# A change to a kernel

A Trainium2 kernel in raw Bass. Each change is traced through the code before it is run; then its result is given, and at the end why.

## The inputs

From the reference program:

~~~python
D_MODEL = 1024
BATCH = 1
SEQ = 512
DEPTH = 1
CTX_LEN = 256
GRID_W = 64
HEAD_DIM = 64
BRANCH_WIDTH = 512
N_BRANCH = 3
A_HEADS = 8
A_KV_HEADS = 2
WINDOW = 128
B_HEADS = 8
B_KV_HEADS = 2
C_HEADS = 4
C_DK = 128
C_DV = 128
CHUNK = 64
BLOCK = 128
D_FF = 2816
CONV_W = 3
ROPE_THETA = 10000.0
AXIS_ROPE_DIM = HEAD_DIM // 2
N_MOD = 6
EPS = 1e-6
NEG_BIG = -1e30
PROJ_SIZES = (A_HEADS * HEAD_DIM, A_KV_HEADS * HEAD_DIM, A_KV_HEADS * HEAD_DIM,
              B_HEADS * HEAD_DIM, B_KV_HEADS * HEAD_DIM, B_KV_HEADS * HEAD_DIM,
              C_HEADS * C_DK, C_HEADS * C_DK, C_HEADS * C_DK, C_HEADS * C_DV, C_HEADS * C_DV,
              N_BRANCH * D_MODEL)
PROJ_WIDTH = sum(PROJ_SIZES)
DEPTH_2 = 2
N_MEM = 256
ROPE_THETA_2 = 500000.0
Q_BLOCK = 128
MLA_HEADS = 8
MLA_NOPE = 64
MLA_ROPE = 32
MLA_V = 64
MLA_Q_LORA = 384
MLA_KV_LORA = 256
SGU_GROUPS = 4
SGU_GROUP_DIM = 64
SGU_WIDTH = SGU_GROUPS * SGU_GROUP_DIM
SGU_CHUNK = 128
DIFF_HEADS = 4
DIFF_QK_DIM = 32
def setup_inputs(seed=0):
    out = dict(first_inputs(seed))
    for name, value in second_inputs(seed + 1).items():
        if name != "x":
            out[name + "_2"] = value
    return out
def setup_inputs(seed=0):
    import zlib
    import numpy as np
    out = dict(_drawn_inputs(seed))
    spreads = {}
    factors = {'norm_mix': 4.802,
     'sink_a': 8.0,
     'qn_b': 8.0,
     'kn_b': 8.0,
     'gn_c': 6.491,
     'b_dw': 4.158,
     'mla_cq_g_2': 8.0,
     'mla_ckv_g_2': 4.38,
     'diff_lam_k1_2': 4.438,
     'diff_lam_k2_2': 3.819,
     'ffn_conv_b_2': 5.833,
     'sgu_norm_g_2': 3.589,
     'sgu_b_s_2': 3.56,
     'diff_sub_g_2': 2.933}
    for name, (base, spread) in spreads.items():
        noise = np.random.default_rng([zlib.crc32(name.encode()), seed]).standard_normal(out[name].shape)
        drawn = base * np.exp(spread * noise) if base else spread * noise
        out[name] = jnp.asarray(drawn.astype(out[name].dtype))
    for name, factor in factors.items():
        out[name] = (out[name] * factor).astype(out[name].dtype)
    return out
~~~

## The kernel

This version passes the check below. Parts that the changes do not touch are left out, as marked.

~~~python
from contextlib import ExitStack
import numpy as np
import concourse.bass as bass
from concourse import mybir
F32 = mybir.dt.float32
F32R = mybir.dt.float32r
I32 = mybir.dt.int32
ALU = mybir.AluOpType
ACT = mybir.ActivationFunctionType
AX = mybir.AxisListType
P = 128
D = 1024
KT = D // P
T = 512
TB = T // P
CT = 256
CB = CT // P
ALLT = CT + T
FF = 2816
FT = FF // P
# ... lines 21 to 29 left out
LEVELS = 7
MOD_BUFFERS = 4
# ... lines 32 to 38 stand in the diff
MOD_FIRST = 2 * KT
MOD_GROUPS = (MOD_TILES - MOD_FIRST) // 4
# ... lines 41 to 91 left out
    at, places = 0, {}
# ... lines 93 to 96 left out
CONST, CONST_W = columns([
# ... lines 98 to 109 left out
def build_program(nc, stream, xT_in, ctxT_in, memT_in, pos_in, const_in, axial_in, par1_in, par2_in, out):
    stack = ExitStack()
    with stack:
# ... lines 113 to 120 left out
        def sb(name, shape, dt=F32):
# ... lines 122 to 128 stand in the diff
        gain_x = sb("gain_x", [P, KT, 2])
        gain_f = sb("gain_f", [P, KT])
        sc = sb("sc", [P, KT, 2])
        lb = sb("lb", [P, 2, 2 * C_HEADS])
        qn_scaled = sb("qn_scaled", [P, 1])
        def to_grid(scope, name):
            rest = -((nc.sbuf_base + 31) // 32 * 32) % (4 * T)
# ... lines 136 to 143 left out
        hT = sb("hT", [P, KT, T])
        h_lo = same_place("h_lo", "hT", [P, KT, T], F32R)
        h_hi = sb("h_hi", [P, KT, T], F32R)
        h_spare = same_place("h_spare", "h_hi", [P, KT, T], F32)
        bank = stack.enter_context(nc.psum_tensor("bank", [P, 8, 512], F32))
# ... lines 149 to 155 stand in the diff
        class Signal:
# ... lines 157 to 164 left out
        slab_loaded = [stack.enter_context(nc.semaphore(f"slab_loaded{r}")) for r in range(RING)]
# ... lines 166 to 170 left out
        class Stream:
            base, fed, begun, pending, rounded, halved = 0, 0, 0, False, 0, 0
# ... lines 173 to 176 left out
            def begin(self, pe, block, whole):
                slab = block // SLAB
                if slab >= self.begun:
                    assert slab == self.begun
                    if whole:
                        pe.wait_ge(slab_loaded[(self.base + slab) % RING], self.loads(slab))
# ... lines 183 to 190 left out
            def round(self, act, slab, loop=None, j=0, free=False):
                g = self.base + slab + j
                turns, slabs = (0, j) if loop is None else (loop, loop * RING + j)
# ... lines 194 to 201 left out
            def halve(self, dve, slab, loop=None, j=0):
# ... lines 203 to 207 left out
            def round_to(self, act, slab, last):
                while self.rounded <= min(slab, last - 1):
                    self.round(act, self.rounded)
                    self.rounded += 1
# ... lines 212 to 219 left out
            def halve_to(self, dve, slab, last):
                while self.halved <= min(slab, last - 1):
                    self.halve(dve, self.halved)
                    self.halved += 1
# ... lines 224 to 248 left out
            def feed(self, sp, last):
                upto_slab = min(last, self.begun + RING - 1)
                while self.fed < upto_slab:
                    s = self.fed
                    g = self.base + s
                    if g >= RING:
                        sp.wait_ge(slab_begun, g - RING + 2)
                    dst = ring[:, g % RING, :, :].rearrange("p b n -> p (b n)")
                    if g - FRONT in (2, 3):
                        halves = stream[FRONT + APART + 2:FRONT + APART + 6:3]
                        if g - FRONT == 2:
                            src = halves[:, :, 0:KT * P].rearrange("s p n -> p s n")
                            dst = dst.rearrange("p (s n) -> p s n", s=2)
                        else:
                            src = halves[1][:, KT * P:2 * KT * P].rearrange("p (k n) -> p k n", n=P)
                            dst = ring[:, g % RING, 1::2, :]
                            sp.dma_start(ring[:, g % RING, 0::2, :], halves[0][:, KT * P:2 * KT * P].rearrange("p (k n) -> p k n", n=P))\
                                .then_inc(half_slab_loaded, 16)
                    elif 0 <= g - FRONT < 8:
                        src = stream[g + APART + (3 if g - FRONT < 2 else 2 if g - FRONT < 6 else -6)]
                    elif 0 <= g - MERGE < len(MERGE_PIECES):
                        *others, (to, of, n) = MERGE_PIECES[g - MERGE]
                        for o_to, o_of, o_n in others:
                            o_slab, o_at = divmod(o_of, SLAB)
                            sp.dma_start(dst[:, o_to * P:(o_to + o_n) * P], stream[MERGE + APART + o_slab][:, o_at * P:(o_at + o_n) * P])\
                                .then_inc(pieces_loaded[g - MERGE], 16)
                        dst = dst[:, to * P:(to + n) * P]
                        src = stream[MERGE + APART + of // SLAB][:, of % SLAB * P:(of % SLAB + n) * P]
                    elif g < RING_SLABS:
                        src = stream[g if g < WHOLE_SLABS else g + APART]
                    else:
                        place = g + APART
                        n = (g - RING_SLABS) % B2_SLABS - MQ_FIRST
                        if 0 <= n < 6:
                            place += MQ_SLABS
                        elif n == 6:
                            place -= 6
                        elif n in (7, 8):
                            place += MQ_SLABS - 1
                        elif 9 <= n < KV_SLABS + MQ_SLABS:
                            place -= KV_SLABS
                        src = stream[place]
                    sp.dma_start(dst, src).then_inc(slab_loaded[g % RING], 16)
                    self.fed += 1
        ws = Stream()
        ws.limit, ws.rounded, ws.halved = RING_SLABS, WHOLE_SLABS, WHOLE_SLABS
# ... lines 295 to 338 left out
        def linear(name, tiles, banks=8, sync=None, operands=(), last_split=None, norm=None, also=None, pool_also=None, pe_also=None, outs=None, busy=0, by_two=False, lead=None):
# ... lines 340 to 353 left out
            four = lead is not None or norm is not None and norm.before and norm.jobs[0]["tiles"] == KT
            def four_tiles(pe):
# ... lines 356 to 359 left out
                def part_of(n, k):
                    products = tiles[n][2]
# ... lines 362 to 384 left out
            def tensor(pe):
# ... lines 386 to 394 left out
                while n < len(tiles):
# ... lines 396 to 399 left out
                    cols, products = tiles[n][1:3]
                    members = len(products["tokens"])
                    for m in range(n, n + members):
                        if norm and len(norm.jobs) > norm.given and m in norm.sum_banks:
                            pe.wait_ge(norm.scale_ready.sem, norm.scale_ready.at(len(norm.jobs) - norm.given))
# ... lines 405 to 409 left out
                    outs = [bank[:, m % banks, 0:cols] for m in range(n, n + members)]
# ... lines 411 to 418 left out
            def last_slab(products):
                return (products["at"] + products["kts"] * products["width"] - 1) // SLAB
            def first_slab():
                return tiles[0][2]["at"] // SLAB
            def scalar(act):
                ws.round_to(act, first_slab(), limit)
                if norm:
# ... lines 426 to 428 left out
                    norm.scalar(act)
                if lead:
                    ws.round_second(act, first_slab() + 1)
                    lead.scalar(act)
                for x, done in zip(operands, rounded):
# ... lines 434 to 440 stand in the diff
# ... lines 441 to 444 left out
            def vector(dve):
# ... lines 446 to 452 left out
                if lead:
                    ws.halve_to(dve, first_slab() + 1, limit)
                    lead.vector(dve, [lambda n=n: ws.halve_to(dve, first_slab() + n, limit) for n in (2, 3)])
                for x, done in zip(operands, rounded):
                    for k in range(x.hi.shape[1]):
                        dve.wait_ge(done.sem, done.at(k + 1))
# ... lines 459 to 465 stand in the diff
# ... lines 466 to 469 left out
                if also and ("dve", len(tiles)) in also:
# ... lines 471 to 481 left out
        def weights_still(at, kts, x, cols=slice(None), first=0):
# ... lines 483 to 495 left out
        class Norms:
            def __init__(self, jobs, squares, scales, sync=None, loaded=None, splits=None, given=False):
# ... lines 498 to 501 left out
                self.starts = [sum(j["tiles"] for j in jobs[:n]) for n in range(len(jobs))]
                total = sum(j["tiles"] for j in jobs)
                self.unsquared = jobs[0]["tiles"] if given else 0
                split = sum(j["tiles"] for j in jobs if j["end"] and j["end"][0] == "split")
# ... lines 506 to 510 left out
                self.halved = (jobs[0]["tiles"] + 1) // 2 if splits and jobs[0]["tiles"] == KT and not jobs[0]["end"][3] else 0
# ... lines 512 to 537 left out
                    self.square(act, 0, range(jobs[0]["tiles"]))
# ... lines 539 to 541 left out
                    more = jobs[n + 1]["tiles"] if n + 1 < len(jobs) else 0
# ... lines 543 to 548 left out
                        act.wait_ge(self.square_summed.sem, self.square_summed.at(starts[n] + j["tiles"] - self.unsquared))
# ... lines 550 to 557 left out
                        for k in range(j["tiles"]):
# ... lines 559 to 575 left out
                    for k in range(j["tiles"]):
                        q = self.starts[n] + k - self.unsquared
                        pe.wait_ge(self.square_ready.sem, self.square_ready.at(q + 1))
                        nc.tensor.matmul(self.sum_bank(n), j["ones"], self.square_at(n, k)[0],
                                         start=k == 0, stop=k == j["tiles"] - 1).then_inc(self.square_summed.sem, 1)
# ... lines 581 to 591 left out
                    for k in range(j["tiles"] + (LAG if split else 0)):
# ... lines 593 to 596 left out
                        if k < j["tiles"]:
# ... lines 598 to 621 left out
                        for k in range(j["tiles"]):
# ... lines 623 to 669 left out
                    nc.tensor.matmul(bank[:, 0, :], con("ones"), self.square_place(0), start=True, stop=False)
                if n == KT - 1:
                    pe.wait_ge(self.square_ready.sem, self.square_ready.at(KT))
                    nc.tensor.matmul(bank[:, 0, :], con("ones"), self.square_place(KT - 1), start=False, stop=True)\
# ... lines 674 to 682 left out
                    nc.tensor.matmul(bank[:, 1, :], con("ones"), self.squares[:, n % SQUARES, :], start=n == 0, stop=n == KT - 1)\
# ... lines 684 to 919 left out
            def products(self, pe, u):
                while self.blocks < self.upto[u]:
                    m, k = divmod(self.blocks, KT)
                    if k == 0 and m > 0:
                        if m <= len(self.turns):
                            pe.wait_ge(self.by_sin.sem, self.by_sin.at(m))
                        else:
                            pe.wait_ge(self.tile_read.sem, self.tile_read.at(m))
                    last = ws.mm(pe, self.tiles[m]["at"] + k, 1, bank[:, 7, :], (h_hi[:, k, :], h_lo[:, k, :]), True, k == 0, k == KT - 1)
                    if k == KT - 1:
                        last.then_inc(self.tile_done.sem, 1)
                    self.blocks += 1
# ... lines 932 to 957 left out
        def paired_attention(name, pairs, unit_of, read_out, work, beside, sink=None):
# ... lines 959 to 1105 left out
        def two_attentions(name, latent, dq, dk, dv, read_latent, read_diff, work, neg_lam):
# ... lines 1107 to 1229 left out
            def vector(dve):
# ... lines 1231 to 1242 left out
                def differences(u):
# ... lines 1244 to 1249 left out
                    nc.vector.scalar_tensor_tensor(diff_probs[:, u % 2, 0, :], diff_probs[:, u % 2, 1, :], diff_stat[:, u % 2, 3, 1:2],
                                                   diff_probs[:, u % 2, 0, :], ALU.mult, ALU.add).then_inc(diff_ready.sem, 1)
# ... lines 1252 to 1279 left out
            def gpsimd(pool):
                for u in range(N):
                    pool.wait_ge(inverse_ready.sem, inverse_ready.at(u + 1))
                    for g in range(2):
                        p = probs[:, u % 2, g, :]
                        nc.gpsimd.tensor_tensor(p, p, stat[:, u % 2, 2, g:g + 1].to_broadcast([P, T]), ALU.mult)\
                            .then_inc(probs_ready.sem, 1)
# ... lines 1287 to 1294 stand in the diff
            acted = Signal("acted", FT)
            gated_ready = Signal("gated", FT + 2)
            first_slab = at // SLAB
# ... lines 1298 to 1314 stand in the diff
            used = Signal("operand_used", FT)
            sum_done = post.sum_done if post else Signal("tile_done", KT)
            def down(pe):
# ... lines 1318 to 1323 left out
                pe.wait_ge(split.sem, split.at(EARLY))
                for k in range(EARLY):
                    for n in (4, 5, 6, 7, 0, 1):
                        if k == 0 and n % 2 == 0:
                            before = FT - 4 + (n // 2 - 2) % 4
                            pe.wait_ge(banks_free.sem, banks_free.at(before + 1 + per_turn))
                        product(k, n)
                pe.wait_ge(banks_free.sem, banks_free.at(FT + per_turn))
# ... lines 1332 to 1334 left out
                for k in range(EARLY, FT - 2):
                    pe.wait_ge(split.sem, split.at(k + 1))
                    for n in range(KT):
                        product(k, n)
                pe.wait_ge(split.sem, split.at(FT))
# ... lines 1340 to 1349 left out
            def tensor(pe):
                def products(n, j):
                    out_ap = pair(j)
                    pe.wait_ge(slab_split, ws.count(first_slab, n) - WHOLE_SLABS)
                    pe.wait_ge(banks_free.sem, banks_free.at(n + 1))
                    for s in range(2):
                        for k in range(KT):
                            w_hi, w_lo = ws.parts((first_slab + j) * SLAB + s * KT + k)
                            x_hi, x_lo = h.part(pe, k)
                            first = nc.tensor.matmul(out_ap[s], w_hi, x_hi, start=k == 0, stop=False)
                            if s == 0 and k == 0:
                                first.then_inc(slab_begun, 1)
                            nc.tensor.matmul(out_ap[s], w_hi, x_lo, start=False, stop=False)
                            last = nc.tensor.matmul(out_ap[s], w_lo, x_hi, start=False, stop=k == KT - 1)
                    last.then_inc(pair_done.sem, 1)
# ... lines 1365 to 1386 left out
                                first.then_inc(slab_begun, 1)
# ... lines 1388 to 1398 stand in the diff
                def upper(k):
# ... lines 1400 to 1406 left out
                    nc.scalar.activation(out, x.whole[:, k, :], ACT.Copy).then_inc(rounded.sem, 1)
                def first_uppers():
                    for k in range(EARLY):
                        upper(k)
                def centers(n, j):
# ... lines 1412 to 1419 left out
                    act.wait_ge(banks_free.sem, banks_free.at(n + (1 + per_turn)))
                    s = 0 if on_first else 1
                    nc.scalar.activation(work[:, j % 2, s, :], work[:, j % 2, s, :], func).then_inc(acted.sem, 1)
                if not post:
                    logs_with_exps(act)
# ... lines 1425 to 1437 stand in the diff
                        post.square(act, n)
                    post.rms(act)
                    ws.round_second(act, (at_down + FT * KT) // SLAB + 1)
# ... lines 1441 to 1443 left out
            def vector(dve):
                nc.vector.memset(small[:, 255:256], 0.0).then_inc(banks_free.sem, per_turn)
                def lower(k):
                    dve.wait_ge(rounded.sem, rounded.at(k + 1))
                    hi = early[:, k, :] if k < EARLY else x.hi[:, k % places, :]
                    nc.vector.tensor_tensor(x.lo[:, k, :], x.whole[:, k, :], hi.bitcast(F32), ALU.subtract).then_inc(split.sem, 1)
                def first_lowers():
                    for k in range(EARLY):
                        lower(k)
                def taps(n, j):
                    dve.wait_ge(center_ready.sem, center_ready.at(n + 1))
                    out_ap = pair(j)
                    for lo, tap in ((1, 0), (0, 2)):
                        for s in range(2):
                            col = n + (s * FT + tap * 2 * FT)
                            w = work[:, j % 2, s, lo:lo + T - 1]
                            last = nc.vector.scalar_tensor_tensor(w, out_ap[s][:, 1 - lo:T - lo], conv_w(col), w,
                                                                  ALU.mult, ALU.add)
# ... lines 1462 to 1464 left out
# ... lines 1465 to 1476 stand in the diff
# ... lines 1477 to 1479 left out
                    if post.left:
                        ws.halve_to(dve, (at_down + FT * KT) // SLAB + 1, ws.limit)
# ... lines 1482 to 1493 left out
            def outs(eng, which):
                for n, (engine, read_out) in enumerate(read_outs):
                    if engine == which:
                        eng.wait_ge(sum_done.sem, sum_done.at(n + 1))
                        read_out(eng, bank[:, n, :])
            def feed(sp):
                if sync:
                    ws.feed(sp, first_slab + FT + RING - 1)
                    sp.wait_ge(banks_free.sem, banks_free.at(FT + per_turn))
                    sync(sp)
                if post and post.to is not None:
                    ws.feed(sp, ws.limit)
                    post.store(sp)
            stage(name, tensor=tensor, scalar=scalar, vector=vector, gpsimd=gpsimd, sync=feed)
        def project(name, at, x, post):
            rounded = Signal("operand_rounded", KT)
# ... lines 1510 to 1521 left out
            def scalar(act):
                ws.round_to(act, at // SLAB, ws.limit)
# ... lines 1524 to 1530 stand in the diff
                post.next_squares(act)
                post.next_rms(act)
            def vector(dve):
                ws.halve_to(dve, at // SLAB, ws.limit)
                for k in range(KT):
                    dve.wait_ge(rounded.sem, rounded.at(k + 1))
# ... lines 1537 to 1543 stand in the diff
                post.vector(dve, (at + KT * KT) // SLAB + 1)
            stage(name, tensor=tensor, scalar=scalar, vector=vector, gpsimd=post.gpsimd)
        def mix_and_memory(x, post, memT, mem_hi, mem_lo, k_out, v_out, h_gain, sub_gain, sync):
            TILES, REST = 4, KT - 2
# ... lines 1548 to 1555 left out
            rounded = Signal("operand_rounded", KT)
# ... lines 1557 to 1601 left out
                        nc.tensor.matmul(bank[:, 0, :], con("ones"), post.squares[:, n % SQUARES, :], start=n == 0, stop=n == KT - 1)\
# ... lines 1603 to 1641 left out
                            last = nc.tensor.matmul(bank[:, 7, 0:MEM], con("ones"), mem_squares[:, k, :], start=k == 0, stop=k == KT - 1)
# ... lines 1643 to 1660 left out
            def scalar(act):
# ... lines 1662 to 1681 left out
                def upper(k):
                    if k >= REST:
                        act.wait_ge(sub_normed.sem, sub_normed.at(k - REST + 1))
                    nc.scalar.activation(x.hi[:, k, :], x.whole[:, k, :], ACT.Copy).then_inc(rounded.sem, 1)
# ... lines 1686 to 1704 left out
                act.wait_ge(sync.loaded.sem, sync.loaded.at(16))
# ... lines 1706 to 1712 stand in the diff
                    if n == 3:
# ... lines 1714 to 1742 left out
            def vector(dve):
                def new_x(n):
# ... lines 1745 to 1749 left out
                    nc.vector.tensor_tensor(xT[:, t, :], xT[:, t, :], post.raw[:, t, :], ALU.add).then_inc(added.sem, 1)
# ... lines 1751 to 1758 left out
                def lower(k):
                    dve.wait_ge(rounded.sem, rounded.at(k + 1))
# ... lines 1761 to 1772 left out
                                                   ALU.mult, ALU.mult).then_inc(sub_normed.sem, 1)
# ... lines 1774 to 1780 stand in the diff
                    if n == 4:
# ... lines 1782 to 1812 left out
        def scan_branch(keys, gates, q, v, y, work):
# ... lines 1814 to 1826 left out
            head_done = Signal("head_done", H)
# ... lines 1828 to 1833 stand in the diff
            turn_bank = update_bank = bank[:, 6:8, :].rearrange("p b n -> p (b n)")
            def split(ap, m):
                return ap.rearrange("p (b h m) -> p b h m", h=2, m=m)
# ... lines 1837 to 1845 left out
            def tensor(pe):
# ... lines 1847 to 1862 left out
                def level(h, l, d):
                    m = 1 << l
                    pe.wait_ge(merged[d].sem, merged[d].at(h * (LEVELS + 1) + l + 1))
                    if l < 2 and h > 0:
                        pe.wait_ge(masked_by_act.sem, masked_by_act.at((LEVELS - BY_DVE) * h))
                    elif 2 <= l < BY_DVE + 2:
                        pe.wait_ge(masked_by_dve.sem, masked_by_dve.at(h * BY_DVE + l - 1))
                    elif l >= BY_DVE + 2:
                        pe.wait_ge(masked_by_act.sem, masked_by_act.at(h * (LEVELS - BY_DVE) + l - 1 - BY_DVE))
# ... lines 1872 to 1934 left out
            def vector(dve):
                def first_products(h, d):
                    if h >= 2:
                        dve.wait_ge(head_done.sem, head_done.at(h - 1))
                    nc.vector.tensor_tensor(queries[:, h % 2, d, :], q[:, h, :], gates[d][:, h, CT:ALLT], ALU.mult)\
# ... lines 1940 to 1946 stand in the diff
                    m = 1 << l
                    dve.wait_ge(level_done[d].sem, level_done[d].at(h * LEVELS + l + 1))
# ... lines 1949 to 1953 left out
                    k, nb = split(keys[d][:, h, :], m)[:, :, j_half[d], :], ALLT // (2 * m)
                    nc.vector.tensor_tensor(k, k, of(t_half[d], 0, nb), ALU.mult).then_inc(merged[d].sem, 1)
                    nc.vector.tensor_tensor(decay(h, d, l + 1), whole[:, :, 0, 0], whole[:, :, 1, 0], ALU.mult)
# ... lines 1957 to 1963 stand in the diff
                def recur(h, d):
# ... lines 1965 to 1990 left out
            def scalar(act):
# ... lines 1992 to 1997 left out
                def mask(h, l):
                    m = 1 << l
                    for d in range(DIRS):
                        act.wait_ge(level_done[d].sem, level_done[d].at(h * LEVELS + l + 1))
# ... lines 2002 to 2008 stand in the diff
# ... lines 2009 to 2024 left out
        inputs_loaded = Signal("inputs_loaded", 16 * 2)
# ... lines 2026 to 2028 left out
        def tmp(name, shape, where=None, dt=F32):
            return new(where or phase, name, shape, dt)
# ... lines 2031 to 2035 left out
# ... lines 2036 to 2043 stand in the diff
            acc = tmp("mod_first_acc", [P, 2, 512], here)
# ... lines 2045 to 2054 left out
            acc_loaded = [Signal(f"acc_loaded{n}", 16) for n in range(BY_DVE_SLABS)]
# ... lines 2056 to 2062 stand in the diff
                    ws.feed(sp, n + 1)
# ... lines 2064 to 2071 stand in the diff
                ws.feed(sp, WHOLE_SLABS)
            def scalar(act):
# ... lines 2074 to 2089 left out
                act.wait_ge(inputs_loaded.sem, inputs_loaded.at(32))
# ... lines 2091 to 2106 left out
                            nc.tensor.matmul(bank[:, 0, at:at + 1], acc[:, s, e * P:(e + 1) * P], con("ones", 1), start=True, stop=True)
# ... lines 2108 to 2112 left out
                        nc.tensor.matmul(bank[:, 5, :], con("ones"), hT[:, 0, :], start=True, stop=True).then_inc(x_summed.sem, 1)
# ... lines 2114 to 2121 left out
            def vector(dve):
# ... lines 2123 to 2158 left out
                nc.vector.scalar_tensor_tensor(gain_x[:, :, :], mod[:, KT:2 * KT, :], 1.0, bcast(p1("norm_mix", KT), 2),
                                               ALU.add, ALU.mult).then_inc(mod_ready.sem, 1)
# ... lines 2161 to 2169 left out
        def attend(which, b, windowed, qk, k, v, work, beside):
                def unit_of(n, tb):
# ... lines 2172 to 2177 left out
                    if windowed:
                        prev, after = lo < tb, hi > tb + 1
                        if prev and after:
                            both = const[:, CONST["mask_prev"]:CONST["mask_prev"] + 2 * P]
# ... lines 2182 to 2191 left out
                paired_attention(f"attend{which}", 4, unit_of, lambda n: yab[:, b, n, :], work, beside,
# ... lines 2193 to 2198 stand in the diff
            ROWS = 2 * C_HEADS
# ... lines 2200 to 2230 left out
            def row_sums(dve, r):
# ... lines 2232 to 2235 left out
                dve.drain()
# ... lines 2237 to 2245 stand in the diff
                    nc.gpsimd.tensor_scalar(z[:, d, n, :], z[:, d, n, :], lb[:, 1, r:r + 1], None, ALU.mult)
            tiles = [("act", T, weights_still(at + n * KT, KT, h), act_copy(cq[:, n, :], ACT.Silu)) for n in range(C_HEADS)]
            also = {}
# ... lines 2249 to 2253 left out
            read = Outs()
            def logs_of(p, first):
                def work(act):
                    read.wait(act, first + 3)
# ... lines 2258 to 2285 left out
            norm = Norms([
                dict(src=lambda k: xT[:, k, :], tiles=KT, cols=T, ones=con("ones"), inv=1.0 / D,
                     gain=lambda k: gain_x[:, k, 0:1], out=lambda k: hT[:, k, :],
                     end=("split", split_hi, split_lo, lambda k: mod[:, k, 0:1])),
                dict(src=lambda k: ctxT[:, k, :], tiles=KT, cols=CT, ones=con("ones"), inv=1.0 / D,
                     gain=lambda k: gain_x[:, k, 1:2], out=lambda k: hcT[:, k, :],
                     end=("split", lambda k: hc_hi[:, k, :], lambda k: hc_lo[:, k, :], lambda k: mod[:, k, 1:2]))],
# ... lines 2293 to 2299 stand in the diff
            work["decays"] = logs
            size = 2 * (CB + TB) * P
# ... lines 2302 to 2307 stand in the diff
        yab = tmp("yab", [P, 2, 4, T], branches)
# ... lines 2309 to 2317 left out
        with ExitStack() as here:
# ... lines 2319 to 2321 left out
            with ExitStack() as f:
                cg = same_place("cg", "gates", [P, C_HEADS, T], F32)
                work = same_place("ropeB", "gates", [P, 2, T], F32, C_HEADS * T * 4)
# ... lines 2325 to 2339 left out
                SCAN, QUERY, KEY = range(4), range(4, 8), range(8, 10)
# ... lines 2341 to 2345 left out
                outs = Outs()
# ... lines 2347 to 2377 left out
                turns = [(kA[:, CT:ALLT], 4)] + [(qkB[:, n, :], None) for n in range(4)] + [(kB[:, CT:ALLT], None)]
# ... lines 2379 to 2421 left out
                also = {("act", 0): lambda act: square_rows(act, SCAN), ("act", 2): lambda act: log_rows(act, SCAN[:2]),
# ... lines 2423 to 2432 left out
            work = (same_place("probs", "hcT", [P, 2, 2, ALLT], F32), probsT, tmp("stat1", [P, 2, 3, 2], here))
# ... lines 2434 to 2442 left out
        with ExitStack() as here:
# ... lines 2444 to 2488 left out
            TILES = len(tiles)
# ... lines 2490 to 2492 left out
            mod_used = Signal("mod_used", MOD_GROUPS * KT)
            mod_summed = Signal("mod_summed", MOD_GROUPS)
            mod_reduced = Signal("mod_reduced", MOD_GROUPS)
            begins = ws.begun
            def load_mod(sp):
                sp.wait_ge(x_again.sem, x_again.at(16))
                for m in range(MOD_GROUPS * KT):
                    ws.feed(sp, begins + 2 + 15 * m // (MOD_GROUPS * KT))
                    if m >= MOD_BUFFERS:
                        sp.wait_ge(mod_used.sem, mod_used.at(m - MOD_BUFFERS + 1))
                    slab, part = divmod(m, 4)
                    sp.dma_start(mod_w[:, m % MOD_BUFFERS, :], stream[FIRST_SLABS + slab][:, part * 512:(part + 1) * 512])\
                        .then_inc(mod_loaded[m % MOD_BUFFERS].sem, 16)
            def mod_step(dve, m):
# ... lines 2507 to 2513 left out
                else:
                    dve.drain()
                    nc.vector.scalar_tensor_tensor(acc, w, sc[:, k, 0:1], acc, ALU.mult, ALU.add).then_inc(mod_used.sem, 1)
# ... lines 2517 to 2519 left out
                    last = nc.tensor.matmul(bank[:, 7, 4 * g + e:4 * g + e + 1], mod_acc[:, g % 2, e * P:(e + 1) * P], con("ones", 1),
                                            start=True, stop=True)
                last.then_inc(mod_reduced.sem, 1)
            def mod_end(dve):
                dve.wait_ge(mod_reduced.sem, mod_reduced.at(MOD_GROUPS))
# ... lines 2525 to 2528 left out
            also = {("dve", n): lambda dve, n=n: [mod_step(dve, m) for m in range(MOD_GROUPS * KT * n // TILES, MOD_GROUPS * KT * (n + 1) // TILES)]
# ... lines 2530 to 2556 left out
                nc.vector.tensor_scalar(a, ang[:, 3, :], con("freq", 1, n), None, ALU.mult)
# ... lines 2558 to 2575 left out
            linear("out", [("dve", T, weights_still(B1_AT["out"] + n * KT, KT, merged_parts), residual(n)) for n in range(KT)],
                   banks=7, operands=[merged_parts], sync=load_positions,
                   also={("dve", 0): mod_end, ("dve", 2): lambda dve: angles(dve, 0), ("dve", 4): lambda dve: angles(dve, 1),
                         ("act", 6): sines}, pe_also={0: lambda pe: mod_reduce(pe, MOD_GROUPS - 1)})
        branches.close()
        def up_down(which, at, func, on_first, conv_w, conv_b, norm_of, down_out=None, post=None, work=None, sync=None, early_of=None):
# ... lines 2582 to 2598 left out
                    lambda h: Norms([dict(src=lambda k: xT[:, k, :], tiles=KT, cols=T, ones=con("ones"), inv=1.0 / D,
                                          gain=lambda k: gain_f[:, k:k + 1], out=lambda k: hT[:, k, :],
                                          end=("split", split_hi, split_lo, lambda k: mod[:, 3 * KT + k, 0:1]))],
                                    squares, scales, splits=[(h, 0)]),
# ... lines 2603 to 2617 left out
        def one_norm(name, src, gain, out, tiles=KT, cols=T, ones="ones", width=D, end=None):
# ... lines 2619 to 2701 left out
                    last = nc.tensor.matmul(bank[:, 6 + m, :], con("ones"), self.squares(m, 0), start=True, stop=True)
# ... lines 2703 to 2782 left out
                                last = nc.tensor.matmul(bank[:, 6 + m, :], con("ones"), low_square[n], start=n == lo, stop=n == hi - 1)
# ... lines 2784 to 3012 left out
    def put(name, a, at=0):
# ... lines 3014 to 3048 left out
    freq = np.zeros((P, 2), np.float32)
# ... lines 3050 to 3068 left out
    def still(m, cols, tiles=None):
# ... lines 3070 to 3081 left out
    def tiles(n, start=0):
# ... lines 3083 to 3088 left out
    for at in (0, 768):
# ... lines 3090 to 3143 left out
    both = np.stack([cols(w["c"][0]), cols(w["c_ctx"])], 2).reshape(P, 2 * KT)
# ... lines 3145 to 3178 left out
~~~

## The check

Each version is built for the chip and then run in the instruction-level simulator with its race detector on. The run must end, and the outputs must be finite and agree with the reference within bounds. A version can fail by a data race, a semaphore race, a deadlock, NaN or inf, wrong values, a read of memory that it has not written, or a refusal by the build. The simulator fills memory that was never written with NaN and refuses most reads of bytes that still belong to an earlier tile.

## Change 1, to the kernel above

~~~diff
--- before.py
+++ after.py
@@ -32,7 +32,8 @@
 C_HEADS = 4
 SLAB = 16
 RING = 4
-HI = 2
+HI = 3
+SLABS_AHEAD = HI - 1
 TOGETHER = 5
 SQUARES = 4
 MOD_TILES = 6 * KT
@@ -122,7 +123,8 @@
             return new(stack, name, shape, dt)
         def same_place(name, of, shape, dt, at=0):
             return nc.alloc_sbuf_tensor_at(own_name(name), shape, dt, offset=place[of] + at)
-        const = sb("const", [P, CONST_W])
+        first_consts, last_consts = slice(0, CONST["levels"]), slice(CONST["freq"], CONST_W)
+        const = sb("const", [P, CONST["levels"] + CONST_W - CONST["freq"]])
         par1 = sb("par1", [P, PAR1_W])
         small = sb("small", [P, 256])
         mod = sb("mod", [P, MOD_TILES, 2])
@@ -149,7 +151,10 @@
         post_gain = small[:, 0:KT]
         first_gain, both_gains = small[:, KT:2 * KT], small[:, 2 * KT:3 * KT]
         def con(name, n=P, at=0):
-            return const[:, CONST[name] + at:CONST[name] + at + n]
+            at += CONST[name]
+            if CONST[name] >= CONST["freq"]:
+                at -= CONST["freq"] - CONST["levels"]
+            return const[:, at:at + n]
         def p1(name, n=1, at=0):
             return par1[:, PAR1[name] + at:PAR1[name] + at + n]
         roles, used_here = {}, {}
@@ -434,7 +439,7 @@
                     for k in range(x.hi.shape[1]):
                         nc.scalar.activation(x.hi[:, k, :], x.whole[:, k, :], ACT.Copy).then_inc(done.sem, 1)
                 for n, (engine, cols, products, out_fn, *before) in enumerate(tiles):
-                    ws.round_to(act, last_slab(products) + (2 if four and n < 2 else 1), limit)
+                    ws.round_to(act, last_slab(products) + SLABS_AHEAD, limit)
                     if also and ("act", n) in also:
                         also["act", n](act)
                     if engine == "act":
@@ -459,7 +464,7 @@
                         nc.vector.tensor_tensor(x.lo[:, k, :], x.whole[:, k, :], x.hi[:, k, :].bitcast(F32), ALU.subtract)\
                             .then_inc(x.ready.sem, 1)
                 for n, (engine, cols, products, out_fn, *before) in enumerate(tiles):
-                    ws.halve_to(dve, last_slab(products) + (2 if four and n < 2 else 1), limit)
+                    ws.halve_to(dve, last_slab(products) + SLABS_AHEAD, limit)
                     if also and ("dve", n) in also:
                         also["dve", n](dve)
                     if engine == "dve":
@@ -1287,8 +1292,7 @@
             stage(name, tensor=tensor, scalar=scalar, vector=vector, gpsimd=gpsimd)
         def ffn(name, at, h, conv_w, conv_b, func, on_first, gated, work, norm, at_down, x, early, read_outs=(), post=None, sync=None):
             EARLY = 2
-            per_turn = RING
-            turns, rest = FT // per_turn - 1, per_turn + FT % per_turn
+            per_turn, rest = RING, RING + FT % RING
             pair_done = Signal("pair_done", FT)
             center_ready = Signal("center_ready", FT)
             banks_free = Signal("banks_free", FT + per_turn)
@@ -1298,17 +1302,12 @@
             def pair(j):
                 return [bank[:, 2 * (j % 4) + s, :] for s in range(2)]
             def loop(eng, body, split=None, between=None):
-                for j in range(rest):
-                    if split and j != 1:
-                        split(eng, first_slab + max(j + 1, 2))
-                    body(j, j)
-                if between:
-                    between()
-                with eng.Fori(0, turns) as it:
-                    for j in range(per_turn):
-                        if split:
-                            split(eng, first_slab + rest, it, j + 1)
-                        body(it * per_turn + (rest + j), rest + j)
+                for n in range(FT):
+                    if n == rest and between:
+                        between()
+                    if split:
+                        split(eng, first_slab + n + SLABS_AHEAD, ws.limit)
+                    body(n, n)
             places = x.hi.shape[1]
             rounded = Signal("operand_rounded", FT)
             split = Signal("operand_split", FT)
@@ -1388,11 +1387,8 @@
                 norm.sums(pe, range(1))
                 keep_busy(pe, 10 if norm.given else 16, 5)
                 two_pairs()
-                for j in range(2, rest):
+                for j in range(2, FT):
                     products(j, j)
-                with pe.Fori(0, turns) as it:
-                    for j in range(per_turn):
-                        products(it * per_turn + (rest + j), rest + j)
                 ws.begun += FT - 2
                 down(pe)
             def scalar(act):
@@ -1425,13 +1421,12 @@
                 ws.round_to(act, first_slab, ws.limit)
                 norm.halfway_scalar = lambda act: ws.round_second(act, first_slab + 1)
                 norm.scalar(act)
-                loop(act, centers, ws.round, first_uppers)
+                loop(act, centers, ws.round_to, first_uppers)
                 logs_with_exps(act)
-                ws.rounded = first_slab + FT + 1
                 for k in range(FT):
                     if EARLY <= k + 2 < FT:
                         upper(k + 2)
-                    ws.round_to(act, (at_down + k * KT) // SLAB + 1, ws.limit)
+                    ws.round_to(act, (at_down + k * KT) // SLAB + SLABS_AHEAD, ws.limit)
                 outs(act, "act")
                 if post:
                     for n in range(KT):
@@ -1465,12 +1460,11 @@
                 ws.halve_to(dve, first_slab, ws.limit)
                 norm.halfway_vector = lambda dve: ws.halve_to(dve, first_slab + 1, ws.limit)
                 norm.vector(dve)
-                loop(dve, taps, ws.halve, first_lowers)
-                ws.halved = first_slab + FT + 1
+                loop(dve, taps, ws.halve_to, first_lowers)
                 for k in range(FT):
                     if EARLY <= k + 2 < FT:
                         lower(k + 2)
-                    ws.halve_to(dve, (at_down + k * KT) // SLAB + 1, ws.limit)
+                    ws.halve_to(dve, (at_down + k * KT) // SLAB + SLABS_AHEAD, ws.limit)
                 outs(dve, "dve")
                 if post:
                     if not post.left:
@@ -1524,7 +1518,7 @@
                 for k in range(KT):
                     nc.scalar.activation(x.hi[:, k, :], x.whole[:, k, :], ACT.Copy).then_inc(rounded.sem, 1)
                 for n in range(KT):
-                    ws.round_to(act, (at + n * KT + KT - 1) // SLAB + 1, ws.limit)
+                    ws.round_to(act, (at + n * KT + KT - 1) // SLAB + SLABS_AHEAD, ws.limit)
                     post.square(act, n)
                 post.rms(act)
                 ws.round_second(act, (at + KT * KT) // SLAB + 1)
@@ -1537,7 +1531,7 @@
                     nc.vector.tensor_tensor(x.lo[:, k, :], x.whole[:, k, :], x.hi[:, k, :].bitcast(F32), ALU.subtract)\
                         .then_inc(x.ready.sem, 1)
                 for n in range(KT):
-                    ws.halve_to(dve, (at + n * KT + KT - 1) // SLAB + 1, ws.limit)
+                    ws.halve_to(dve, (at + n * KT + KT - 1) // SLAB + SLABS_AHEAD, ws.limit)
                     if n == 0:
                         post.read_first(dve)
                     post.add_square(dve, n)
@@ -1706,7 +1700,7 @@
                 for k in range(KT):
                     nc.scalar.activation(mem_squares[:, k, :], memT[:, k, :], ACT.Square).then_inc(mem_squared.sem, 1)
                 for n in range(KT):
-                    ws.round_to(act, (at + n * KT + KT - 1) // SLAB + 1, ws.limit)
+                    ws.round_to(act, (at + n * KT + KT - 1) // SLAB + SLABS_AHEAD, ws.limit)
                     post.square(act, n)
                     if n in LEFT:
                         leave(n)
@@ -1774,7 +1768,7 @@
                 lower(6)
                 lower(7)
                 for n in range(KT):
-                    ws.halve_to(dve, (at + n * KT + KT - 1) // SLAB + 1, ws.limit)
+                    ws.halve_to(dve, (at + n * KT + KT - 1) // SLAB + SLABS_AHEAD, ws.limit)
                     if n == 0:
                         post.read_first(dve)
                     post.add_square(dve, n)
@@ -1828,6 +1822,7 @@
             head_read = Signal("head_read", H)
             order = [list(range(NB)), [1, 0] + list(range(NB - 1, CB - 1, -1))]
             t_half, j_half = [1, 0], [0, 1]
+            levels = work["levels"]
             queries, decays, masked, diag = work["queries"], work["decays"], work["masked"], work["diag"]
             keys_n, states = work["keys_n"], work["states"]
             diag_bank = bank[:, 4, :]
@@ -1940,7 +1935,7 @@
                         .then_inc(merged[d].sem, 1)
                 def mask_diagonal(h):
                     dve.wait_ge(diag_done.sem, diag_done.at(h + 1))
-                    mask = con("levels", P, LEVELS * P).rearrange("p (o n) -> p o n", o=1).to_broadcast([P, TB, P])
+                    mask = levels[:, LEVELS * P:(LEVELS + 1) * P].rearrange("p (o n) -> p o n", o=1).to_broadcast([P, TB, P])
                     nc.vector.tensor_tensor(diag.rearrange("p (b n) -> p b n", n=P), diag_bank.rearrange("p (b n) -> p b n", n=P),
                                             mask, ALU.mult).then_inc(diag_masked.sem, 1)
                 def merge(h, l, d):
@@ -1957,7 +1952,7 @@
                 def mask(h, l):
                     if l >= 2 or h > 0:
                         dve.wait_ge(intra_done.sem, intra_done.at(h * LEVELS + (l - 1 if l >= 2 else 0)))
-                    ones = con("levels", P, (LEVELS - 1 - l) * P).rearrange("p (o n) -> p o n", o=1).to_broadcast([P, TB, P])
+                    ones = levels[:, (LEVELS - 1 - l) * P:(LEVELS - l) * P].rearrange("p (o n) -> p o n", o=1).to_broadcast([P, TB, P])
                     nc.vector.tensor_tensor(masked[:, l % 2, :].rearrange("p (b n) -> p b n", n=P),
                                             scores_of(l).rearrange("p (b n) -> p b n", n=P), ones, ALU.mult)\
                         .then_inc(masked_by_dve.sem, 1)
@@ -2002,7 +1997,8 @@
                     act.wait_ge(intra_done.sem, intra_done.at(h * LEVELS + l - 1))
                     for g in range(P // m):
                         out = masked[:, l % 2, :].rearrange("p (b n m) -> p b n m", b=TB, m=m)[:, :, g, :]
-                        ones = con("levels", 1, (LEVELS - 1 - l) * P + g * m)
+                        at = (LEVELS - 1 - l) * P + g * m
+                        ones = levels[:, at:at + 1]
                         last = nc.scalar.activation(out, scores_of(l).rearrange("p (b n m) -> p b n m", b=TB, m=m)[:, :, g, :],
                                                     ACT.Copy, scale=ones)
                     last.then_inc(masked_by_act.sem, 1)
@@ -2036,8 +2032,7 @@
         x_scales = yc[:, 0:2, :]
         levels_loaded = Signal("levels_loaded", 16)
         def load_levels(sp):
-            at = slice(CONST["levels"], CONST["reset"])
-            sp.dma_start(const[:, at], const_in[:, at]).then_inc(levels_loaded.sem, 16)
+            sp.dma_start(levels, const_in[:, CONST["levels"]:CONST["reset"]]).then_inc(levels_loaded.sem, 16)
         with ExitStack() as here:
             scr = tmp("scr", [P, 4, 2 * C_HEADS], here)
             rows = tmp("mod_rows", [2, MOD_BY_PE * 4 * P], here)
@@ -2056,7 +2051,6 @@
             x_squared = Signal("x_squared", KT)
             x_added = Signal("x_added", 1)
             x_summed = Signal("x_summed", 1)
-            C_FIRST = CONST["levels"]
             def sync(sp):
                 sp.dma_start(par1[:, :], par1_in).then_inc(params_in.sem, 16)
                 for n in range(BY_DVE_SLABS):
@@ -2064,8 +2058,8 @@
                     sp.dma_start(h_spare[:, 4 * n:4 * n + 4, :].rearrange("p k n -> p (k n)"), stream[WHOLE_SLABS + n])\
                         .then_inc(acc_loaded[n].sem, 16)
                 ws.feed(sp, RING)
-                sp.dma_start(const[:, 0:C_FIRST], const_in[:, 0:C_FIRST]).then_inc(inputs_loaded.sem, 16)
-                sp.dma_start(const[:, CONST["freq"]:CONST_W], const_in[:, CONST["freq"]:CONST_W]).then_inc(inputs_loaded.sem, 16)
+                sp.dma_start(const[:, first_consts], const_in[:, first_consts]).then_inc(inputs_loaded.sem, 16)
+                sp.dma_start(con("freq", last_consts.stop - last_consts.start), const_in[:, last_consts]).then_inc(inputs_loaded.sem, 16)
                 for n in range(2):
                     sp.dma_start(xT[:, 4 * n:4 * n + 4, :], xT_in[:, 4 * n:4 * n + 4, :]).then_inc(x_loaded[n].sem, 16)
                 sp.dma_start(first_gain, par2_in[0][:, PAR2["mix_pre"]:PAR2["mix_pre"] + KT]).then_inc(gain_loaded.sem, 16)
@@ -2193,6 +2187,7 @@
                                  sink=(lambda n: p1("sink", 8).rearrange("p (g n) -> p g n", g=2)[:, :, n:n + 1]) if windowed else None)
         with ExitStack() as s:
             z = tmp("z", [P, 2, C_HEADS, ALLT], s)
+            levels = tmp("levels", [P, 2 * (LEVELS + 1) * P], s)[:, :]
             cq = tmp("cq", [P, C_HEADS, T], s)
             v = tmp("vC", [P, CB + TB, C_HEADS, P], s)
             at = B1_AT["C"]
@@ -2237,9 +2232,9 @@
                 nc.vector.scalar_tensor_tensor(zr, zr, 0.0, l1, ALU.max, ALU.add)
                 nc.vector.tensor_tensor(l2, sr, l2, ALU.add).then_inc(sums_ready.sem, 1)
             def rows_scaled(pool):
-                both = con("levels", LEVELS * P)
+                both = levels[:, 0:LEVELS * P]
                 pool.wait_ge(levels_loaded.sem, levels_loaded.at(16))
-                nc.gpsimd.tensor_tensor(both, both, con("levels", LEVELS * P, (LEVELS + 1) * P), ALU.add)
+                nc.gpsimd.tensor_tensor(both, both, levels[:, (LEVELS + 1) * P:(2 * LEVELS + 1) * P], ALU.add)
                 for r in range(ROWS):
                     d, n = row_of(r)
                     pool.wait_ge(keys_exp.sem, keys_exp.at(r + 1))
@@ -2293,7 +2288,8 @@
                 squares, x_scales, load_context, loaded=(1, ctx_in), splits=[(h, 0), (hc, KT)], given=True)
             after_c = B1_AT["A"] // SLAB
             ws.limit = after_c + RING - 1
-            linear("projC", tiles, last_split=after_c, norm=norm, also=also, pool_also=rows_scaled, outs=read, busy=4, by_two=True)
+            assert after_c % HI == HI - 1
+            linear("projC", tiles, last_split=after_c + 1, norm=norm, also=also, pool_also=rows_scaled, outs=read, busy=4, by_two=True)
             h.ready = hc.ready = None
             work = {}
             work["queries"] = ring[:, (after_c + RING - 1) % RING, :, :].rearrange("p (u d a) c -> p u d (a c)", u=2, d=2)
@@ -2302,6 +2298,7 @@
             work["keys_n"], work["states"] = (ring_spare[:, m * size:(m + 1) * size].rearrange("p (d b n) -> p d b n", d=2, n=P)
                                               for m in range(2))
             work["masked"] = ring_spare[:, 2 * size:2 * size + 1024].rearrange("p (u n) -> p u n", u=2)
+            work["levels"] = levels
             work["diag"] = in_x[:, C_HEADS * ALLT:C_HEADS * ALLT + T]
             scan_branch([z[:, d, :, :] for d in range(2)], sums, cq, v, yc, work)
             ws.limit = RING_SLABS + RING
~~~

### Trace

1. Hunks in order.
   - `HI` 2→3, with `SLABS_AHEAD = 2`.
   - `const` loses columns levels..freq, and `con` shifts names at or after freq.
   - `linear` (ACT and DVE) looks ahead by 2 slabs.
   - `ffn`: the `Fori` is unrolled to 22 pairs, the assignments to `ws.rounded`/`ws.halved` go, and the down part looks ahead by 2.
   - `project` and `mix_and_memory` look ahead by 2.
   - `scan_branch` reads masks from `work["levels"]` on DVE and ACT.
   - `load_levels` writes a new tile `levels` in scope `s`. The constant loads go through `first_consts` and `con("freq", ...)`.
   - `rows_scaled` (Pool) uses the tile.
   - `projC` gets `last_split=after_c + 1` and an assert on `after_c % HI`.

2. `const`. With L = `CONST["levels"]` and F = `CONST["freq"]`, the width is L + CONST_W - F. `con("freq", CONST_W - F)` starts at F - (F - L) = L and ends at the tile's end. The first DMA fills 0..L, the second L..end, so every byte has a writer. `inputs_loaded` still gets 2×16, matching `at(32)`.

3. Does anyone bypass `con`? `attend` takes `const[:, CONST["mask_prev"]:CONST["mask_prev"] + 2 * P]`. This is right only if `mask_prev` lies before levels. The column list is left out, so this stays open.

4. `levels` tile. Its width is 2·8·128 = 2048 columns, 8 KiB. Readers use 0..7P, the diagonal 7P..8P, and 8P..15P, all inside. The DMA source is levels..reset; its width is in the omitted list, and two halves of 8P fit it. The mask at l=6 is columns 0..P, and at l=0 it is 6P..7P, as before. ACT's `scale=ones` is a [P,1] SBUF operand, legal, and Pool touches only SBUF.

5. Is `levels` defined when `load_levels` runs? The printed `sync` of the first stage goes from par1 through the feeds without calling it. Its call is in omitted lines, so only a call before scope `s` would fail. In `rows_scaled`, `pool.wait_ge(levels_loaded.sem, levels_loaded.at(16))` stands before the first access, closing the DMA-to-Pool order.

6. Lookahead in steady state. Slab g's high part is expected at g % HI; `round` is left out. At a tile ending in slab s, the old code rounded s+1 into s-1's slot of two. The new code rounds s+2 into slot (s+2)%3 = (s-1)%3, again that of s-1. Both need slab s to have begun, so this wait is no later in PE's progress. The load of s+2 waits `slab_begun` for g-RING+2 = s, which means slab s-1 has begun. That is met earlier.

7. `ffn`, by hand. n=0 rounds up to first+2. n=1 rounds first+3, needing first+1 begun, which `two_pairs` does. n=6 runs `between`, then first+8. n=21 rounds first+23, needing first+21 begun. The `Fori` body used j = 6..9 with n = 4·it+j, so j%4 and j%2 equal n%4 and n%2; passing `body(n, n)` keeps banks and halves of `work`. `banks_free` still starts with `per_turn` = 4. `rest` is 4+2 = 6, so `between` stands where it did. The HI=3 slot would not repeat in a four-slab `Fori`, and the unrolling removes that case.

8. The down part. 22·8 = 176 blocks are 11 slabs. At k=2 ACT does upper(4), then rounds down+3, needing down+1 begun, which is row 2. Its `split` needs upper(2), issued at k=0. At k=20 ACT rounds down+12, needing down+10 begun, with row 21's upper already issued at k=19. No cycle.

9. Double rounding? After this, `ws.round_second(act, (at_down + FT * KT) // SLAB + 1)` names down+12, already rounded. Whether `round_second` skips a rounded slab is in omitted lines. An unconditional second rounding would read a halved slab and add an increment. `halve_to` is a no-op there by its `while`. This is open too.

10. `projC` to the scan. `keys_n`, `states` and `masked` use 2·1536+1024 = 4096 elements, two slabs of 2048. If `ring_spare` is the high ring, they cover slots 0 and 1. Slab after_c sits in slot 2 by `assert after_c % HI == HI - 1`, and survives. `queries` takes ring slot (after_c+3)%4, while `ws.limit = after_c + RING - 1` loads only after_c..after_c+2. Closed on that reading.

11. Does a feed tied to DVE still keep up? `load_mod` does `ws.feed(sp, begins + 2 + 15 * m // 64)` and then waits for step m-4. DVE at tile n has done c = 64n/TILES steps, so the fed count reaches about begins+2+15(c+4)//64. The new halving of s+2 needs s+3 slabs fed before `also["dve", n]` runs, one more than before. With 12 slabs over 24 tiles: n=2 has s=1 (relative), needs 4, and c=5 gives 2+2 = 4; n=12 has s=6, needs 9, and c=32 gives 10. It holds. With about 15 or 16 slabs it would stall both sides. The tile list is left out, so this is the main deadlock risk, unproved.

12. Space. If the high ring has `HI` slabs, it grows by 16·128·4 = 8 KiB. `const` falls by levels..freq, at least the levels' width, and the levels tile returns only inside scope `s`. The rest of the total cannot be formed.

13. Weighing. The slot arithmetic, the unrolled loop, the scan's reserved slot and the constant loads agree. The open places are the paced feed in `load_mod` (deadlock), then `round_second`, `mask_prev` and space. The riskiest new access is rounding s+2 over s-1's slot. On the printed order it needs the same begun slab as before, and for `projC` the assert on `after_c % HI` closes the scan's overlap. No failure is shown by the printed lines, so a pass is forecast with modest confidence.

Verdict before the run: it passes the check (chance of passing: 60 in 100).

### Result

The version deadlocked.

~~~text
DeadlockException: Deadlock detected!
simulate(): machine quiescent with 22 timeline(s) still parked — deadlock:
  Core 0: SP waits for DVE, DVE waits for ACT, ACT waits for SP.
  Core 0: SP is stuck at I-6409 (DMACopy, kernel.py:2501): mod_used (Sem187) is 47 and must be >= 48. DVE I-6822 (TensorScalarPtr, kernel.py:2513) would add 1, but comes 2 instructions after I-6819, where DVE is stuck; 16 more instructions would add to it.
  Core 0: DVE is stuck at I-6819 (TensorTensor, kernel.py:211): slab_rounded (Sem111) is 32 and must be >= 33. ACT I-6531 (Activation, kernel.py:206) would add 1, but comes 1 instruction after I-6530, where ACT is stuck; 166 more instructions would add to it.
  Core 0: ACT is stuck at I-6530 (EventSemaphore, just before kernel.py:206): slab_loaded2 (Sem102) is 144 and must be >= 160. SP I-6411 (DMACopy, kernel.py:296) would add 16, but comes 1 instruction after I-6409, where SP is stuck; 41 more instructions would add to it.
  Core 0: PL is stuck at I-6919 (EventSemaphore): ba
~~~

## Trying a fix

Step 11 found this. SP's `mod_used` 47 of 48 means `m` = 51, where `load_mod` has fed 2+11 = 13 slabs. ACT's `slab_loaded2` 144 of 160 is the fourteenth, fed at `m` = 52; DVE's `slab_rounded` 32 of 33 waits on ACT. The feed needs one slab more.

~~~diff
--- before.py
+++ after.py
@@ -2495,5 +2495,5 @@
                 sp.wait_ge(x_again.sem, x_again.at(16))
                 for m in range(MOD_GROUPS * KT):
-                    ws.feed(sp, begins + 2 + 15 * m // (MOD_GROUPS * KT))
+                    ws.feed(sp, begins + SLABS_AHEAD + 1 + 15 * m // (MOD_GROUPS * KT))
                     if m >= MOD_BUFFERS:
                         sp.wait_ge(mod_used.sem, mod_used.at(m - MOD_BUFFERS + 1))
~~~

The lookahead grew by one slab and the paced feed now grows by one at every `m`, so the margin of the passing kernel returns; at `m` = 51 it feeds 14. The added load waits for the slab three before it to begin, here relative slab 10, which PE should reach from earlier tiles. No space or count changes. Left-out `round_second` and later syncs may still hide a fault, so a pass is likely, not certain. Chance of passing: 77 in 100.

The patched version passed the check.

The run confirms that one more slab in the paced feed removes the deadlock; it does not test `round_second` alone, and the patched version was not run on a chip. The patch cures the fault and keeps the whole change. It gives up a little freedom in SP's order: a slab load, with its wait for an earlier slab to begin, now comes before some modulation loads that it used to follow. Keeping a lookahead of one slab in this `linear` call would also restore the margin, but it would take back part of the change. The tile list and the slabs that PE has begun at each step are left out, so that the new count suffices at every `m` rests on the run, not on the printed lines.

## Why change 1 failed

SP issues slab loads and modulation loads in one in-order stream, so a slab load that ACT needs cannot pass an earlier wait for DVE's modulation steps. In `linear`, `round_to` and `halve_to` stand before `also["dve", n]`, which holds `mod_step`; the slab they ask for must therefore be fed before SP waits for that tile's steps. Before the change the lookahead of one slab protected these lines: it asked for one slab fewer at the same step. A chip would hang as well: these are real semaphore waits and in-order streams, and the Trainium skill's page on debugging hangs lists unsatisfiable waits as a cause.

The trace in hindsight. Step 11 stood at the right cycle and let it go. It derived 2 + 15(c+4)//64 and the need of s+3 slabs correctly, then tested them "With 12 slabs over 24 tiles", two numbers that no printed line gives, at two points only. Its own remark that "about 15 or 16 slabs" would stall was the better case, since the pacing line prints 15.

Taking that pace as a model, s = 15c//64, c = 47 gives s = 11 and a need of 14 against 13 fed. The old need, s+2 = 13, just fitted. The model is rough: the tile list is left out, and slabs fed before this stage can shift its first points.

Step 6 was also incomplete: what it says of the wait on `slab_begun` holds, but in this stage the load of s+2 also stands behind SP's wait on `mod_used`, which it did not weigh. Step 13 then forecast a pass although step 11 had left the deadlock unproved. Step 9's doubt about `round_second` touches lines that the patched version keeps unchanged, and that version passed.

To carry over. When a change makes consumers look further ahead, recompute every place where the loads are paced by a hand-set count and share an in-order queue with waits on those consumers. Test the count over all trips against the real list of tiles; where that is not at hand, use the pace that the count's own constant implies, and treat the answer as a model.
